# A change to a kernel

A Trainium2 kernel in raw Bass. Each change is traced through the code before it is run; then its result is given, and at the end why.

## The inputs

From the reference program:

~~~python
D_MODEL = 1024
BATCH = 1
SEQ = 512
DEPTH = 2
CTX_LEN = 256
GRID_W = 64
Q_BLOCK = 128
ROPE_THETA = 10000.0
EPS = 1e-6
F_GROUPS = 4
F_GROUP_DIM = 128
F_WIDTH = F_GROUPS * F_GROUP_DIM
MLA_HEADS = 8
MLA_Q_RANK = 256
MLA_KV_RANK = 256
MLA_NOPE_DIM = 64
MLA_ROPE_DIM = 32
MLA_QK_DIM = MLA_NOPE_DIM + MLA_ROPE_DIM
MLA_V_DIM = 64
MLA_WIDTH = MLA_HEADS * MLA_V_DIM
GQA_HEADS = 8
GQA_KV_HEADS = 2
GQA_GROUP = GQA_HEADS // GQA_KV_HEADS
GQA_HEAD_DIM = 64
GQA_WIDTH = GQA_HEADS * GQA_HEAD_DIM
GQA_KV_WIDTH = GQA_KV_HEADS * GQA_HEAD_DIM
N_BRANCHES = 3
D_FF = 4 * D_MODEL
N_MOD = 6
KV_COLS = MLA_KV_RANK + MLA_ROPE_DIM + 2 * GQA_KV_WIDTH
KV_SPLITS = (MLA_KV_RANK, MLA_KV_RANK + MLA_ROPE_DIM, MLA_KV_RANK + MLA_ROPE_DIM + GQA_KV_WIDTH)
REST_SPLITS = (F_WIDTH, F_WIDTH + MLA_Q_RANK, F_WIDTH + MLA_Q_RANK + GQA_WIDTH)
IN_COLS = KV_COLS + F_WIDTH + MLA_Q_RANK + GQA_WIDTH + N_BRANCHES * D_MODEL
HEAD_DIM = 64
N_A_LAYERS = DEPTH // 2
MEM_HEADS = 4
def setup_inputs(seed=0):
    out = dict(first_inputs(seed))
    for name, value in second_inputs(seed + 1).items():
        if name != "x":
            out[name + "_2"] = value
    return out
def setup_inputs(seed=0):
    import zlib
    import numpy as np
    out = dict(_drawn_inputs(seed))
    spreads = {}
    factors = {'ctx': 7.273,
     'b_ada': 4.072,
     'b_gate': 8.0,
     'mla_q_g': 8.0,
     'mla_kv_g': 8.0,
     'w_uq': 6.29,
     'w_uk': 6.879,
     'gqa_q_g': 8.0,
     'gqa_k_g': 8.0,
     'a_norm_2': 3.991,
     'a_q_norm_2': 8.0,
     'a_k_norm_2': 7.757,
     'a_lambda_q1_2': 3.689,
     'a_subln_2': 7.095,
     'kv_norm_2': 8.0,
     'b_norm_2': 8.0,
     'mem_norm_2': 8.0,
     'mem_q_norm_2': 8.0,
     'mem_k_norm_2': 8.0}
    for name, (base, spread) in spreads.items():
        noise = np.random.default_rng([zlib.crc32(name.encode()), seed]).standard_normal(out[name].shape)
        drawn = base * np.exp(spread * noise) if base else spread * noise
        out[name] = __import__('jax').numpy.asarray(drawn.astype(out[name].dtype))
    for name, factor in factors.items():
        out[name] = (out[name] * factor).astype(out[name].dtype)
    return out
~~~

## The kernel

This version passes the check below. Parts that the changes do not touch are left out, as marked.

~~~python
from collections import namedtuple
from contextlib import ExitStack, contextmanager
import itertools
from math import sqrt
import numpy as np
import concourse.bass as bass
from concourse import mybir
F32 = mybir.dt.float32
F32R = mybir.dt.float32r
I32 = mybir.dt.int32
ALU = mybir.AluOpType
ACT = mybir.ActivationFunctionType
AX_X = mybir.AxisListType.X
ds = bass.ds
P = 128
D = 1024
KD = D // P
S, M = 512, 256
T = S + M
XT, CT, NT = S // P, M // P, T // P
DEPTH = 2
# ... lines 22 to 34 left out
ALPHA = (2.0 * DEPTH) ** 0.25
# ... lines 36 to 52 left out
        self.sem, self.n = sem, 0
class Chain:
    def __init__(self, sem):
        self.sem, self.base, self.k = sem, 0, 0
    def link(self, eng, ins):
        self.k += 1
        ins.then_inc(self.sem, 1)
        eng.wait_ge(self.sem, self.base + self.k)
# ... lines 61 to 78 left out
def build(nc, A, out):
    ctx = ExitStack()
    with ctx:
# ... lines 82 to 89 left out
        def signal(name):
            return Signal(ctx.enter_context(nc.semaphore(name)))
# ... lines 92 to 99 left out
        U = placed("U", 34128)
        ident = sb("ident", P)
        rope = sb("rope", XT, 96)
        modc = sb("modc", DEPTH, 6 * KD, 2)
# ... lines 104 to 133 left out
        ps = ctx.enter_context(nc.psum_tensor("ps", [P, 8, 512], F32))
        x_d = nc.dram_tensor("x_scratch", (P, XT, D), F32).ap()
        hi_d = nc.dram_tensor("hi_scratch", (P, KD, T), F32).ap()
        mod_d = nc.dram_tensor("mod_scratch", (DEPTH, 2, 6 * D), F32).ap()
# ... lines 138 to 140 left out
        mm_done = signal("mm_done")
        evac_done = signal("evac_done")
# ... lines 143 to 151 left out
        root_ready = signal("root_ready")
        turn_done = signal("turn_done")
        turn_taken = signal("turn_taken")
        hi_ready = signal("hi_ready")
        ht_ready = signal("ht_ready")
        hi_stored = signal("hi_stored")
        dft_loaded = signal("dft_loaded")
        hi_back = signal("hi_back")
        scales_ready = signal("scales_ready")
        wo_loaded = signal("wo_loaded")
        g_loaded = signal("g_loaded")
        gb_loaded = signal("gb_loaded")
        gb_scaled = signal("gb_scaled")
        x_loaded = signal("x_loaded")
        ctx_loaded = signal("ctx_loaded")
        c_loaded = signal("c_loaded")
# ... lines 168 to 173 stand in the diff
        x_back = signal("x_back")
        st_ready = signal("st_ready")
        p_ready = signal("p_ready")
        p_rounded = signal("p_rounded")
        p_split = signal("p_split")
        pv_done = signal("pv_done")
        m_ready = signal("m_ready")
        m_taken = signal("m_taken")
        n_ready = signal("n_ready")
        n_taken = signal("n_taken")
        row_loaded = signal("row_loaded")
        j_ready = signal("j_ready")
        j_rounded = signal("j_rounded")
        j_split = signal("j_split")
        v_rounded = signal("v_rounded")
        v_split = signal("v_split")
# ... lines 190 to 203 left out
        credited = [mm_done, evac_done, act_done, dve_done, xn_ready, scores_ready, o_done]
        dve_chain = Chain(ctx.enter_context(nc.semaphore("dve_chain")))
# ... lines 206 to 219 left out
        def split_operand(src, hi, lo, n):
            with block() as b:
                @b.scalar
                def _(act):
                    for k in range(KD):
                        act.activation(hi[:, k, 0:n], src[:, k, 0:n], ACT.Copy).then_inc(act_done.sem, 1)
                @b.vector
                def _(dve):
                    for k in range(KD):
                        dve.wait_ge(act_done.sem, act_done.n + k + 1)
                        last = dve.tensor_tensor(lo[:, k, 0:n], src[:, k, 0:n], hi[:, k, 0:n].bitcast(F32), ALU.subtract)
                    dve_chain.link(dve, last)
# ... lines 232 to 237 left out
        def first_loads(sp, wait):
            if at_stream[0] < len(streams):
                _, _, issue = streams[at_stream[0]]
                for s in range(SLOTS):
                    wait(s)
                    for d in issue(sp, s, s):
                        d.then_inc(ring_full[s].sem, 16)
        def gemm(G, mms, evac, depth, split=None, join=True, ready=None, loads=None, macs=None, behind=None, between=None):
            n, parts, issue = streams[at_stream[0]]
            at_stream[0] += 1
            with block(join) as b:
                @b.sync
                def _(sp):
                    for i in range(n // 2 - 1):
                        for s in range(SLOTS):
                            if macs:
                                macs.sp(sp, i * 2 + s)
                            sp.wait_ge(mm_done.sem, i * (2 * G) + mm_done.n + (s + 1) * G)
                            for d in issue(sp, s, i * 2 + s + 2):
                                d.then_inc(ring_full[s].sem, 16)
                    def free(s):
                        if macs:
                            macs.sp(sp, n - 2 + s)
                        sp.wait_ge(mm_done.sem, mm_done.n + (n - 1 + s) * G)
                    if loads:
                        loads(sp, free)
                    else:
                        first_loads(sp, free)
                @b.tensor
                def _(pe):
                    def body(i):
                        for s in range(SLOTS):
                            pe.wait_ge(ring_full[s].sem, i * (16 * parts) + ring_full[s].n + 16 * parts)
                            for g in range(G):
# ... lines 272 to 289 left out
                                last.then_inc(mm_done.sem, 1)
# ... lines 291 to 324 left out
                        b.vector(splitter)
                    else:
                        b.gpsimd(splitter)
                    for s in range(SLOTS):
                        w_rounded[s].n += pieces * n // 2
                        w_split[s].n += pieces * n // 2
            for s in range(SLOTS):
                ring_full[s].n += 16 * parts * (n // 2)
            mm_done.n += n * G
            evac_done.n += n * G
        def loop(n, body):
            for i in range(n // 2):
                body(i)
        MODROW = U[0:2, 6 * D:8 * D]
        BIAS = view(8 * D, DEPTH, P)
        sil = stat[:, 16:32].rearrange("p (k c) -> p k c", c=2)
        def start():
# ... lines 342 to 353 stand in the diff
                def _(act):
                    cc = stat[:, 0:16].rearrange("p (k c) -> p k c", c=2)
# ... lines 356 to 361 stand in the diff
                def _(pool):
                    for sg in credited:
                        pool.sem_inc(sg.sem, CREDIT)
                @b.vector
                def _(dve):
                    dve.memset(cst[:, 0:1], EPS)
                    dve.memset(cst[:, 1:2], 1.0)
                    for i in range(2):
                        for j in range(2):
                            dve.memset(pick[:, i, j:j + 1], 1.0 if i == j else 0.0)
# ... lines 372 to 378 stand in the diff
                    pe.wait_ge(bias_loaded.sem, 48)
                    for l in range(DEPTH):
                        last = pe.transpose(ps[:, 7, l * 6 * KD:(l + 1) * 6 * KD], BIAS[0:6 * KD, l, :],
                                            ident[0:6 * KD, 0:6 * KD])
                    last.then_inc(bias_turned.sem, 1)
                    pe.wait_ge(sil_ready.sem, 1)
                @b.vector
                def _(dve):
                    dve.wait_ge(bias_turned.sem, 1)
                    turned = ps[:, 7, 0:DEPTH * 6 * KD].rearrange("p (l j) -> p l j", l=DEPTH)
                    for c in range(2):
# ... lines 390 to 409 stand in the diff
                @b.vector
                def _(dve):
                    dve.wait_ge(mod_turned.sem, 1)
                    m = modc[:, 0, 0:2 * KD, :]
                    dve.tensor_tensor(m, m, ps[:, 7, 0:4 * KD].rearrange("p (a b) -> p a b", b=2),
                                      ALU.add).then_inc(mod_ready.sem, 1)
        MAC_W = [view(30144 + i * 1024, 2, 512) for i in range(2)]
        MAC_ACC = view(32192, 2, 512)
        MAC_ROW = view(33216, 512)
        class Macs:
            done = 0
            def __init__(self, units, conds, bank, first=0):
                self.units, self.conds, self.bank, self.first = units, conds, bank, first
                self.base = Macs.done
                Macs.done += len(units)
                self.rows = {u: sum(p % 3 == 2 for _, p, _ in units[:u]) for u in range(len(units) + 1)}
                self.row_base = mac_stored.n // 16
# ... lines 427 to 436 left out
            def sp(self, sp, slot_index):
# ... lines 438 to 446 left out
                if u is not None:
                    l, part, half = self.units[u]
                    if part % 3 == 2:
                        col = part * D + half * 512
                        sp.wait_ge(mac_stored.sem, 16 * (self.row_base + self.rows[u]))
                        for r in range(2):
                            sp.dma_start(MAC_ROW[r:r + 1, :], A["b_ada"][l:l + 1, col:col + 512]).then_inc(mac_bias.sem, 16)
# ... lines 454 to 518 left out
                def _(sp):
                    with nc.allow_non_contiguous_dma("columns of small parameters"):
                        for part in range(2):
                            sp.dma_start(bgate[:, part, :], A["b_gate"][l].rearrange("(j p) -> p j", p=P)).then_inc(loaded.sem, 16)
                        sp.dma_start(gcol[:, 0:2], A["mla_kv_g"][l].rearrange("(j p) -> p j", p=P)).then_inc(loaded.sem, 16)
                        sp.dma_start(gcol[:, 2:4], A["mla_q_g"][l].rearrange("(j p) -> p j", p=P)).then_inc(loaded.sem, 16)
                    sp.dma_start(grow[:, 0, :], A["gqa_q_g"][l].partition_broadcast(P)).then_inc(loaded.sem, 16)
                    sp.dma_start(grow[:, 1, :], A["gqa_k_g"][l].partition_broadcast(P)).then_inc(loaded.sem, 16)
                    sp.wait_ge(loaded.sem, loaded.n + 96)
# ... lines 528 to 545 left out
        Pass = namedtuple("Pass", "xn turned taken hi ht var root")
# ... lines 547 to 553 left out
        def spread(dve, p, t, eps, j, square=False):
# ... lines 555 to 562 left out
            dve.wait_ge(root_ready.sem, p.root + j + 1)
# ... lines 564 to 567 left out
        def root(act, p, t, j):
            act.wait_ge(var_ready.sem, p.var + j + 1)
            act.activation(ROOT[:, t:t + 1], RSTD[:, t:t + 1], ACT.Sqrt).then_inc(root_ready.sem, 1)
# ... lines 571 to 574 left out
        def turn_tile(pe, p, n, xn, bank):
            pe.wait_ge(xn_ready.sem, p.xn + n + 1)
            if n >= 2:
                pe.wait_ge(turn_taken.sem, p.taken + n - 1)
            for k in range(KD):
                last = pe.transpose(ps[:, bank + k // 4, k % 4 * P:(k % 4 + 1) * P], xn[:, k * P:(k + 1) * P], ident[:, :])
            last.then_inc(turn_done.sem, 1)
        def place_tile(act, p, l, part, t, bank):
# ... lines 583 to 591 left out
            act.activation(HT_HI[:, :, tokens], HT[:, :, tokens], ACT.Copy).then_inc(hi_ready.sem, 1)
        def gain_tile(act, p, n, t, bank):
# ... lines 594 to 600 left out
            act.activation(HT_HI[:, :, tokens], HT[:, :, tokens], ACT.Copy).then_inc(hi_ready.sem, 1)
        def rest_tile(pool, p, t, n=None):
            tokens = slice(t * P, (t + 1) * P)
            pool.wait_ge(hi_ready.sem, p.hi + (t if n is None else n) + 1)
            pool.tensor_tensor(HT_LO[:, :, tokens], HT[:, :, tokens], HT_HI[:, :, tokens].bitcast(F32),
                               ALU.subtract).then_inc(ht_ready.sem, 1)
        def store_hi(sp, p):
            sp.wait_ge(hi_ready.sem, p.hi + NT)
            sp.dma_start(hi_d, HT_HI[:, :, :].bitcast(F32)).then_inc(hi_stored.sem, 16)
        XNS = view(0, NT, D)
        def first_ht():
            p = tile_pass(NT, NT)
            with block(False) as b:
                @b.vector
                def _(dve):
                    for t in range(NT):
                        if t == 0:
                            dve.wait_ge(x_loaded.sem, 16)
                        if t == XT:
                            dve.wait_ge(ctx_loaded.sem, 16)
# ... lines 621 to 631 stand in the diff
                def _(sp):
# ... lines 633 to 639 stand in the diff
                    act.wait_ge(mod_ready.sem, 1)
                    for t in range(NT):
                        place_tile(act, p, 0, 0, t, 2 * (t % 2))
                @b.gpsimd
                def _(pool):
                    for t in range(NT):
                        rest_tile(pool, p, t)
            loaded.n += 96
            hi_stored.n += 16
            return p
        HT_HI = rounded_view("ht_hi", "U", at_ot, KD, T)
        PROJECT_W = [rounded_view(f"project_w_hi{s}", "U", at_xn + D + s * KD * 320, KD * 320) for s in range(SLOTS)]
        def project(nt, width, col, dst, join=True, ready=None, macs=None):
            def mms(s, g, d):
                tokens = slice(g * P, (g + 1) * P)
                return [(4 + d, width, [p for k in range(KD) for p in parts(HT_HI[:, k, tokens], HT_LO[:, k, tokens],
                                                                           *weight_parts(s, PROJECT_W, width, k, 0, width))])]
            def evac(b, n):
                @b.scalar
                def _(act):
                    def body(i):
                        for s in range(2):
                            for g in range(nt):
                                d = s * nt + g
                                act.wait_ge(mm_done.sem, i * (2 * nt) + mm_done.n + d + 1)
                                act.activation(dst[:, g, ds(i * (2 * width) + col + s * width, width)],
                                               ps[:, 4 + d % 4, 0:width], ACT.Copy).then_inc(evac_done.sem, 1)
                    loop(n, body)
# ... lines 668 to 674 left out
        def fourier_loads(now):
            sp = nc.sync
            sp.wait_ge(xn_ready.sem, now.xn + NT)
# ... lines 678 to 681 left out
        def fourier(nt):
# ... lines 683 to 688 left out
            with block() as b:
                @b.sync
                def _(sp):
                    sp.wait_ge(hi_stored.sem, hi_stored.n)
                @b.tensor
                def _(pe):
                    def sums(i):
                        t0, n, toks, step, f = groups[i]
                        for trig in range(2):
# ... lines 698 to 704 left out
                            last.then_inc(mm_done.sem, 1)
                    def transform(i):
# ... lines 707 to 711 left out
                        last.then_inc(mm_done.sem, 1)
# ... lines 713 to 721 left out
                def _(act):
                    def sums(i):
                        t0, n, toks, step, f = groups[i]
                        half = toks // 2
                        for trig in range(2):
                            src, to = ps[:, 2 * (i % 2) + trig], AB[i % 2][:, trig]
                            act.wait_ge(mm_done.sem, mm_done.n + sums_at(i, trig))
                            act.activation(to[:, 0:half + 1], src[:, 0:half + 1], ACT.Copy, scale=sqrt(step))
                            act.activation(to[:, half + 1:toks], src[:, half - 1:0:-1], ACT.Copy,
                                           scale=(1 - 2 * trig) * sqrt(step)).then_inc(evac_done.sem, 1)
                    def transform(i):
                        t0, n, toks, step, f = groups[i]
                        act.wait_ge(mm_done.sem, mm_done.n + transform_at(i))
                        act.activation(FT[:, f, t0 * P:t0 * P + toks], ps[:, 4 + i % 2, 0:toks],
                                       ACT.Copy).then_inc(evac_done.sem, 1)
# ... lines 737 to 746 left out
            mm_done.n += 3 * N
# ... lines 748 to 819 left out
        def transposes(jobs, stores=()):
            with block() as b:
                @b.tensor
                def _(pe):
                    for n, (srcs, evs) in enumerate(jobs):
                        pe.wait_ge(evac_done.sem, evac_done.n + n - 3)
                        for i, src in enumerate(srcs):
                            w = src.shape[1]
                            last = pe.transpose(ps[0:w, 2 * (n % 4) + i // 4, (i % 4) * P:(i % 4 + 1) * P], src,
                                                ident[:, :])
                        last.then_inc(mm_done.sem, 1)
                @b.scalar
                def _(act):
                    for n, (srcs, evs) in enumerate(jobs):
                        act.wait_ge(mm_done.sem, mm_done.n + n + 1)
                        if before := sum(a < n and a % 2 == n % 2 for a, _, _ in stores):
                            act.wait_ge(tile_stored[n % 2].sem, tile_stored[n % 2].n + 16 * before)
                        for dst, (r0, r1), (c0, c1), gain in evs:
                            src = ps[r0:r1, 2 * (n % 4):2 * (n % 4) + 2, :].rearrange("p a b -> p (a b)")[:, c0:c1]
                            last = (act.activation(dst, src, ACT.Copy) if gain is None
                                    else act.activation(dst, src, ACT.Copy, scale=gain) if isinstance(gain, float)
# ... lines 841 to 843 left out
                def _(sp):
                    for after, dram, sbuf in stores:
                        sp.wait_ge(evac_done.sem, evac_done.n + after + 1)
                        sp.dma_start(dram, sbuf).then_inc(tile_stored[after % 2].sem, 16)
                    if stores:
                        for i in range(2):
                            sp.wait_ge(tile_stored[i].sem, tile_stored[i].n + 16 * sum(a % 2 == i for a, _, _ in stores))
            mm_done.n += len(jobs)
# ... lines 852 to 865 left out
        def up(nt, nq):
# ... lines 867 to 877 left out
            with block(False) as b:
                @b.tensor
                def _(pe):
                    for s in range(2):
                        pe.wait_ge(ring_full[s].sem, ring_full[s].n + 16 * parts)
                    for g, (pairs, cols, _, _) in enumerate(groups):
                        pe.wait_ge(evac_done.sem, evac_done.n + g - 7)
                        for k, (lhsT, rhs) in enumerate(pairs):
                            last = pe.matmul(ps[:, g % 8, 0:cols], lhsT, rhs, start=(k == 0), stop=(k == 1))
                        last.then_inc(mm_done.sem, 1)
                @b.scalar
                def _(act):
                    for g, (pairs, cols, dst, gain) in enumerate(groups):
                        act.wait_ge(mm_done.sem, mm_done.n + g + 1)
                        src = ps[:, g % 8, 0:cols]
                        if len(dst.shape) == 3:
                            src = src.rearrange("p (h d) -> p h d", d=NOPE)
                        (act.activation(dst, src, ACT.Copy) if gain is None else
                         act.activation(dst, src, ACT.Copy, scale=gain)).then_inc(evac_done.sem, 1)
                @b.sync
                def _(sp):
                    sp.wait_ge(mm_done.sem, mm_done.n + len(groups))
                    for d in streams[at_stream[0]][2](sp, 0, 0):
                        d.then_inc(ring_full[0].sem, 16)
# ... lines 902 to 919 left out
                def _(pool):
                    kr = P1[:, 0:nt, KR_COL:KR_COL + ROT]
                    for h in range(H):
                        last = pool.tensor_copy(KF[:, 0:nt, h, NOPE:QK], kr)
                    last.then_inc(ones_ready.sem, 1)
# ... lines 925 to 928 left out
            mm_done.n += len(groups)
# ... lines 930 to 953 left out
        def attend(l, nq):
# ... lines 955 to 1005 left out
            v_mm, v_evac = mm_done.n, evac_done.n
# ... lines 1007 to 1009 left out
            with block(False) as b:
                @b.sync
                def _(sp):
                    for h in range(HEADS):
                        past(sp, n_taken, nt_0, h + 1)
                        sp.dma_start(row(h)[:, 0:nq * P].rearrange("a (t q) -> a t q", q=P).bitcast(F32),
                                     NMT[0:nq, :].bitcast(F32)).then_inc(row_loaded.sem, 16)
                        if H < h <= H + 4:
                            past(sp, pv_done, pv_0, H * UH)
                            hi_again(sp, 2 * (h - H - 1))
                @b.tensor
                def _(pe):
                    def piece(h, i):
                        n = piece_at[h] + i
                        past(pe, j_split, js_0, n)
                        for what, tiles, at in piece_parts(h, i):
                            for t in tiles:
                                src = q_cols(h, t) if what == "q" else k_cols(h, t)
                                c = at + t % XT * P
                                last = pe.transpose(ps[0:QK if mla(h) else HD, 4, c:c + P], src, ident[:, :])
# ... lines 1030 to 1047 left out
                    def maxima_turned(h):
                        past(pe, m_taken, mt_0, (h + 1) * MM)
                        pe.transpose(ps[0:nq, 0, 0:P], NM[:, h % 2, 0:nq], ident[:, :]).then_inc(n_ready.sem, 1)
# ... lines 1051 to 1087 left out
                    def up_values(t):
# ... lines 1089 to 1092 left out
                        last.then_inc(mm_done.sem, 1)
# ... lines 1094 to 1112 left out
                def _(act):
                    def piece(h, i):
# ... lines 1115 to 1117 left out
                        for what, tiles, at in piece_parts(h, i):
# ... lines 1119 to 1121 left out
                            last = act.activation(dst[0:w, c0:c1], src, ACT.Copy)
                            if not mla(h):
                                again = KL[kbuf(h)][0:HD] if what == "k" else QH[h % HB][HD:P]
                                last = act.activation(again[:, c0:c1], src, ACT.Copy)
                        last.then_inc(j_rounded.sem, 1)
                    def exponentials(g):
# ... lines 1128 to 1135 left out
                        act.activation(PH[g % PB][:, :], PF[g % PB], ACT.Copy).then_inc(p_rounded.sem, 1)
# ... lines 1137 to 1146 left out
                    for n, (kind, h, i) in enumerate(prologue):
                        if kind == "piece":
                            piece(h, i)
                        if (t := value_tile(n)) is not None:
                            past(act, mm_done, v_mm, t + 1)
                            act.activation(VF[:, t, :], ps[:, 5 + t % 3, :], ACT.Copy).then_inc(evac_done.sem, 1)
# ... lines 1153 to 1275 left out
            for sg in (mm_done, evac_done):
# ... lines 1277 to 1303 left out
        def gated(l, nq, macs):
# ... lines 1305 to 1315 left out
            def evac(b, n):
                @b.scalar
                def _(act):
                    def body(i):
                        for s in range(2):
                            for g in range(G):
                                br, (c0, c1) = g % 3, halves[g // 3]
                                act.wait_ge(mm_done.sem, i * (2 * G) + mm_done.n + s * G + g + 1)
                                act.activation(SIG[br][:, 0:c1 - c0], ps[:, 2 * br, 0:c1 - c0], ACT.Sigmoid,
                                               bias=bgate[:, g // 3, ds(i * 2 + s + br * KD, 1)]).then_inc(act_done.sem, 1)
                    loop(n, body)
# ... lines 1327 to 1385 left out
        def mix_norm(l, nq, G, macs):
# ... lines 1387 to 1393 left out
            with block(False) as b:
                @b.tensor
                def _(pe):
                    for i, (t, h) in enumerate(order):
# ... lines 1398 to 1414 left out
                        if h == 0 and t >= 2:
                            turn_tile(pe, p, t - 2, mix_xn(l, t - 2), mix_turn_bank(l, t - 2))
# ... lines 1417 to 1454 left out
                def _(act):
                    act.wait_ge(mixed.sem, mixed_now)
                    act.wait_ge(ring_full[1].sem, ring_full[1].n + 16)
                    for q in range(W_PIECES // 2):
                        two = slice(q * 2 * WN // W_PIECES, (q + 1) * 2 * WN // W_PIECES)
                        act.activation(W_HI[1][:, two], ring[1][:, two], ACT.Copy).then_inc(w_rounded[1].sem, 1)
                    for t in range(nq):
# ... lines 1462 to 1465 left out
                        root(act, p, t, 2 * t)
                        root(act, p, t, 2 * t + 1)
# ... lines 1468 to 1512 left out
        def w2_chunk(sp, l, s, c, halves=1):
# ... lines 1514 to 1518 left out
        def mlp(l, nq, mix, wo_done_at):
# ... lines 1520 to 1529 left out
            h_ready, h_taken, a_ready = mm_done, evac_done, dve_done
# ... lines 1531 to 1534 left out
            more = l + 1 < DEPTH
# ... lines 1536 to 1548 left out
            with block(False) as b:
                @b.sync
                def _(sp):
# ... lines 1552 to 1570 left out
                    first_loads(sp, lambda s: sp.wait_ge(z_ready.sem, z_ready.n + LAST * Z))
# ... lines 1572 to 1575 left out
                    def _(sp):
                        sp.dma_start(x_d, X[:, 0:XT, :]).then_inc(x_stored.sem, 16)
                @b.tensor
                def _(pe):
                    def hidden(c):
                        w = W1 if c else W2
                        pe.wait_ge(split[w].sem, split[w].n + c)
                        for g in range(groups(c)):
                            f, (c0, c1) = g % CH, halves_of(c)[g // CH]
                            if c == 0 and g in late:
                                turn_tile(pe, mix, late[g], mix_xn(l, late[g]), mix_turn_bank(l, late[g]))
# ... lines 1587 to 1626 left out
                    for n, t in enumerate(mem):
                        turn_tile(pe, p, n, X[:, t, :], 2 * n)
# ... lines 1629 to 1634 left out
                    for z in range(Z):
                        if z >= 4:
                            output(z, (LAST - 1) * Z, [(LAST - 1, W2), (LAST, W1)])
                        if z % 2 == 0 and z >= 4:
                            turn_tile(pe, p, first + z // 2 - 2, xn, 2 * (z // 2 % 2))
                    for t in range(nq - 2, nq):
                        turn_tile(pe, p, first + t, xn, 2 * (t % 2))
                placed_at = {2: 2, 3: 3} if l else late
                @b.scalar
                def _(act):
# ... lines 1645 to 1649 left out
                    def round_(s, n, w=slice(0, WN)):
# ... lines 1651 to 1654 left out
                        act.activation(W_HI[s][:, w], ring[s][:, w], ACT.Copy).then_inc(rounded[s].sem, 1)
                    for c in range(CHUNKS):
                        if c == 4 and not more:
                            second_turns(act)
                        if c == 5:
                            for n, t in enumerate(mem):
                                root(act, p, t, n)
# ... lines 1662 to 1682 left out
                    for t in range(nq):
                        if t >= 2:
                            placed(t - 2)
                        root(act, p, t, first + 2 * t)
                        root(act, p, t, first + 2 * t + 1)
# ... lines 1688 to 1693 left out
                        else:
                            act.activation(xn, X[:, t, :], ACT.Copy, scale=RSTD[:, t:t + 1]).then_inc(xn_ready.sem, 1)
# ... lines 1696 to 1755 left out
                def _(pool):
                    for t in late.values():
                        rest_tile(pool, mix, t)
                    for n, t in enumerate(mem):
                        rest_tile(pool, p, t, n)
                    for t in range(nq):
                        rest_tile(pool, p, t, first + t)
# ... lines 1763 to 1868 left out
        def project2(tiles, width, src, dst, w_hi=None, join=True, ready=None, bank=0, behind=None, beside=None,
# ... lines 1870 to 1880 left out
            def evac(b, n):
                @b.scalar
                def _(act):
                    def body(i):
                        for s in range(2):
                            for g in range(n0):
# ... lines 1887 to 1889 left out
                                act.wait_ge(mm_done.sem, i * (2 * n0) + mm_done.n + d + 1)
                                act.activation(dst[:, g, ds(i * (2 * width) + s * width, width)],
                                               ps[:, bank + d % 4, 0:width], ACT.Copy).then_inc(evac_done.sem, 1)
# ... lines 1893 to 1895 left out
        def features(tiles, src, dst, func, w_hi, by="vector", beside=None, hi=None, lo=None, scale=1.0, join=True, gain=None,
# ... lines 1897 to 1900 left out
            def evac(b, n):
                @b.scalar
                def _(act):
                    for g in range(2 * tiles):
                        if beside:
                            beside(act, g)
                        act.wait_ge(mm_done.sem, mm_done.n + g + 1)
                        if hi:
                            act.activation(dst[:, g, :], ps[:, g % 4, :], func, scale=scale)
                            act.activation(hi[g][:, :], ps[:, g % 4, :], func, scale=scale).then_inc(evac_done.sem, 1)
                        else:
                            act.activation(dst[:, g, :], ps[:, g % 4, :], func).then_inc(evac_done.sem, 1)
                if hi:
                    @b.gpsimd
                    def _(pool):
                        for g in range(2 * tiles):
                            pool.wait_ge(evac_done.sem, evac_done.n + g + 1)
                            pool.tensor_tensor(lo[:, g, :], dst[:, g, :], hi[g][:, :].bitcast(F32), ALU.subtract)
# ... lines 1919 to 1927 left out
        class HeadNorms:
# ... lines 1929 to 1948 left out
            def root(self, act):
                act.wait_ge(var_ready.sem, self.var)
                act.activation(ROOT[:, 0:self.count], RS[:, 0:self.count], ACT.Sqrt).then_inc(root_ready.sem, 1)
# ... lines 1952 to 1977 left out
        class Out:
# ... lines 1979 to 1991 left out
            def round(self, act, i):
                act.wait_ge(ring_full[i].sem, self.full[i] + 16)
                for k in self.order:
                    act.activation(OUT_W[self.l][i][k][:, :], slot(i, KD, 512)[:, k, :], ACT.Copy).then_inc(w_rounded[i].sem, 1)
# ... lines 1996 to 2000 left out
            def products(self, pe, i, t, k):
# ... lines 2002 to 2006 left out
                if k == self.order[-1]:
                    last.then_inc(mm_done.sem, 1)
# ... lines 2009 to 2015 left out
            def finish(self, which, banks_read, entry=None):
                with block(entry is None) as b:
                    @b.sync
                    def _(sp):
                        first_loads(sp, lambda i: sp.wait_ge(mm_done.sem, mm_done.n + (i + 1) * XT))
                    @b.scalar
                    def _(act):
                        self.round(act, 1)
                    @b.tensor
                    def _(pe):
                        self.first(pe, which)
                        banks_read(pe)
                        pe.wait_ge(w_split[1].sem, self.split[1] + KD)
                        for t in range(XT):
                            for k in self.order:
                                self.products(pe, 1, t, k)
                            if entry and t >= 2:
                                entry.turn(pe, t - 2)
                    @b.vector
                    def _(dve):
                        self.rest(dve, 1)
                        for i in range(2):
                            for t in range(XT):
                                dve.wait_ge(mm_done.sem, mm_done.n + i * XT + t + 1)
# ... lines 2040 to 2048 left out
                mm_done.n += 2 * XT
        class Entry:
# ... lines 2051 to 2059 left out
            def turn(self, pe, t):
                turn_tile(pe, self.p, t, self.source(t), self.bank(t))
# ... lines 2062 to 2068 left out
            def place(self, act, t):
# ... lines 2070 to 2072 left out
                if t < XT:
                    first = B_FIRST[:, :, tokens], B_NEXT[:, :, tokens]
                    act.activation(first[0], four[0], ACT.Copy)
                    act.activation(first[1], four[1][:, 0:2, :], ACT.Copy)
                    act.activation(B_LAST[:, :, tokens], four[1][:, 2:4, :], ACT.Copy)
                    for i in range(2):
                        last = act.activation(HT[:, 4 * i:4 * i + 4, tokens], four[i], ACT.Copy)
# ... lines 2080 to 2101 left out
            def weights_rounded(self, act, q):
                act.wait_ge(w_scaled.sem, q + 1)
                c = slice(q * 768, (q + 1) * 768)
                act.activation(B_W[0][:, c], ring[0][:, c], ACT.Copy).then_inc(w_rounded[0].sem, 1)
# ... lines 2106 to 2141 left out
        def softmaxes(l, qm, out):
# ... lines 2143 to 2165 left out
            times = sorted(
# ... lines 2167 to 2177 left out
                [(ms_at[h] + 1, 5, "root", c, h) for h, c in enumerate(heads_done)] +
# ... lines 2179 to 2218 left out
            with block(False) as b:
# ... lines 2220 to 2231 left out
                def _(pe):
                    def piece(c, i):
                        n = 2 * c + i
                        past(pe, j_split, js_0, n)
                        for t in range(CT if i and jobs[c].mem else XT):
                            last = pe.transpose(ps[0:HD, 3, t * P:(t + 1) * P], k_cols(c, t) if i else q_cols(c, t), ident[:, :])
# ... lines 2238 to 2253 left out
                    def maxima_turned(c):
                        past(pe, m_taken, mt_0, max_at[c + 1])
                        pe.transpose(ps[0:XT, 0, 0:P], NM2[:, c % 2, :], ident[:, :]).then_inc(n_ready.sem, 1)
# ... lines 2257 to 2320 left out
                def _(act):
                    def piece(c, i):
# ... lines 2323 to 2325 left out
                        act.activation((kh if i else qh)[x][0:HD, 0:n], src, ACT.Copy)
                        again = kl[x][0:HD, 0:n] if i else qh[x][HD:P, 0:n]
                        act.activation(again, src, ACT.Copy).then_inc(j_rounded.sem, 1)
# ... lines 2329 to 2335 left out
                    def values_rounded(c):
# ... lines 2337 to 2339 left out
                        act.activation(hi, src, ACT.Copy).then_inc(v_rounded.sem, 1)
# ... lines 2341 to 2363 left out
                    for g in range(END):
# ... lines 2365 to 2367 left out
                        for kind, c, i in due(g, "piece", "v hi", "sums", "root"):
# ... lines 2369 to 2377 left out
                def _(dve):
# ... lines 2379 to 2435 left out
                    dve.wait_ge(mm_done.sem, mm_done.n)
# ... lines 2437 to 2722 left out
        def second_block():
            def ready(pe, g):
                if g == 0:
                    pe.wait_ge(z_taken.sem, z_taken.n)
                pe.wait_ge(ht_ready.sem, now.ht + CT + g + 1)
# ... lines 2728 to 2741 left out
            def beside(act, slot_index, g):
                if slot_index == 6 and g == 2:
                    differential.root(act)
# ... lines 2745 to 2761 left out
            features(3, split_b, K6, ACT.Copy, B_W, hi=K6H, lo=K6L, gain=2, join=False, ready=mem_placed)
# ... lines 2763 to 2773 left out
            def beside(act, g):
                if g == 1:
                    norms.root(act)
            heads_normed.n += 1
            features(3, split_b, Q6, ACT.Copy, B_W, beside=beside, hi=Q6H, lo=Q6L, scale=HD ** -0.5, gain=3, join=False,
# ... lines 2779 to 2784 left out
        def values_and_entry(entry):
# ... lines 2786 to 2795 left out
            def beside(act, slot_index, g):
                if slot_index == 1 and g == 3:
                    root(act, entry.p, XT + 1, XT + 1)
                    entry.place(act, XT)
            with block(False) as b:
                @b.scalar
                def _(act):
                    root(act, entry.p, 0, 0)
                    entry.weights_rounded(act, 0)
                    for t in range(1, XT):
                        entry.weights_rounded(act, t)
                        root(act, entry.p, t, t)
                        entry.place(act, t - 1)
                    root(act, entry.p, XT, XT)
                    entry.place(act, XT - 1)
                @b.gpsimd
                def _(pool):
                    entry.scaled(pool, 0)
                    for q in range(1, 4):
                        entry.scaled(pool, q)
                        entry.weights_rest(pool, q - 1)
                    entry.weights_rest(pool, 3)
                    for t in range(XT):
                        entry.rest(pool, t)
# ... lines 2820 to 2822 left out
                def _(act):
                    entry.place(act, XT + 1)
                @b.gpsimd
                def _(pool):
                    for t in range(XT, NT):
                        entry.rest(pool, t)
        def memory_and_queries(split_b, entry):
# ... lines 2830 to 2839 left out
            def evac(b, n):
                @b.scalar
                def _(act):
                    for s in range(2):
                        for g in range(4):
                            act.wait_ge(mm_done.sem, mm_done.n + s * 4 + g + 1)
                            dst = QM2[:, g, :] if s else MK[1][:, g % 2, g // 2 * 256:g // 2 * 256 + 256]
                            act.activation(dst, ps[:, g, 0:256], ACT.Copy).then_inc(evac_done.sem, 1)
# ... lines 2848 to 2856 left out
        def normed_heads(tiles, src, dst, w_hi, memory):
# ... lines 2858 to 2860 left out
                def _(dve):
                    dve.wait_ge(evac_done.sem, evac_done.n)
                    norms.squares(dve, range(2))
                    norms.means(dve)
                    norms.normed(dve)
                    norms.gained(dve)
                    dve.sem_inc(heads_normed.sem, 1)
            heads_normed.n += 1
            def beside(act, g):
                if g == 4:
                    norms.root(act)
            with block(False) as b:
                @b.scalar
                def _(act):
                    act.wait_ge(ring_full[0].sem, ring_full[0].n + 16)
                    for q in range(4):
                        piece = slice(q * tiles * 2 * P, (q + 1) * tiles * 2 * P)
                        act.activation(w_hi[0][:, piece], ring[0][:, piece], ACT.Copy).then_inc(w_rounded[0].sem, 1)
            features(tiles, src, dst, ACT.Silu, w_hi, ("rest", "gpsimd"), beside, join=False)
        stream(4, 1, columns(A["w_ada"][0], KD, 512))
        for l in range(DEPTH):
# ... lines 2882 to 2885 left out
        stream(8, 1, columns(A["a_w_in_2"][0], KD, 320))
        stream(2, 1, columns(A["mem_w_kv_2"][0], KD, 256))
        stream(2, 1, columns(A["a_w_in_2"][0], KD, 512, A_IN - D))
        stream(2, 1, columns(A["a_w_out_2"][0], KD, 512))
        def memory_issue(sp, s, load):
            if s == 0:
                return [sp.dma_start(slot(0, KD, 512), rows(A["mem_w_kv_2"][1]))]
            return [sp.dma_start(slot(1, KD, 256), rows(A["b_w_in_2"][0])[:, :, SB_H * HD:SB_H * HD + MEM_W])]
        stream(2, 1, columns(A["w_kv_shared_2"], KD, 384, SB_H * HD))
        stream(2, 1, columns(A["w_kv_shared_2"], KD, 384))
        stream(2, 1, memory_issue)
        stream(2, 1, columns(A["b_w_in_2"][0], KD, 384))
        stream(2, 1, columns(A["b_w_in_2"][0], KD, 512, B_IN - D))
        stream(2, 1, columns(A["b_w_out_2"][0], KD, 512))
        start()
        now = first_ht()
        for l in range(DEPTH):
# ... lines 2903 to 2908 stand in the diff
            fourier_loads(now)
            project(nq, REST // 4, KV_COLS, P1, False, macs=early)
            fourier(nq)
            latents(NT, nq)
            up(NT, nq)
            attend(l, nq)
            macs = Macs([(l, part, half) for part in (2, 3, 4, 5) for half in range(2)], 1 if last else 2, 7)
            G = gated(l, nq, macs)
            mix, wo_done_at = mix_norm(l, nq, G, macs)
            now = mlp(l, nq, mix, wo_done_at)
        second_block()
        with block() as b:
            @b.sync
            def _(sp):
                sp.dma_start(out.rearrange("a (t p) d -> p (a t) d", p=P), X[:, 0:XT, :]).then_inc(stored.sem, 16)
                sp.wait_ge(stored.sem, stored.n + 16)
def constants():
# ... lines 2926 to 2941 left out
    return {
# ... lines 2943 to 2945 left out
        "ident": np.eye(P, dtype=np.float32),
# ... lines 2947 to 2963 left out
~~~

## The check

Each version is built for the chip and then run in the instruction-level simulator with its race detector on. The run must end, and the outputs must be finite and agree with the reference within bounds. A version can fail by a data race, a semaphore race, a deadlock, NaN or inf, wrong values, a read of memory that it has not written, or a refusal by the build. The simulator fills memory that was never written with NaN and refuses most reads of bytes that still belong to an earlier tile.

## Change 1, to the kernel above

~~~diff
--- before.py
+++ after.py
@@ -168,6 +168,7 @@
         bias_loaded = signal("bias_loaded")
         sil_ready = signal("sil_ready")
         bias_turned = signal("bias_turned")
+        bias_taken = signal("bias_taken")
         mod_turned = signal("mod_turned")
         mod_ready = signal("mod_ready")
         x_stored = signal("x_stored")
@@ -342,12 +343,8 @@
             with block(False) as b:
                 @b.sync
                 def _(sp):
-                    sp.dma_start(ident[:, :], A["ident"]).then_inc(bias_loaded.sem, 16)
-                    for l in range(DEPTH):
-                        sp.dma_start(BIAS[0:6 * KD, l, :], A["b_ada"][l].rearrange("(j p) -> j p", p=P)
-                                     ).then_inc(bias_loaded.sem, 16)
+                    first_loads(sp, lambda s: None)
                     sp.dma_start(X[:, 0:XT, :], A["x"].rearrange("a (t p) d -> p (a t) d", p=P)).then_inc(x_loaded.sem, 16)
-                    first_loads(sp, lambda s: None)
                     sp.dma_start(X[:, XT:NT, :], A["ctx"].rearrange("a (t p) d -> p (a t) d", p=P)).then_inc(ctx_loaded.sem, 16)
                     sp.dma_start(rope[:, :, :], A["rope"].rearrange("(t p) c -> p t c", p=P)).then_inc(loaded.sem, 16)
                 @b.scalar
@@ -356,6 +353,10 @@
                     with nc.allow_non_contiguous_dma("columns of the conditionings"):
                         act.dma_start(cc[:, :, 0:1], A["c"].rearrange("a (k p) -> p k a", p=P)).then_inc(c_loaded.sem, 16)
                         act.dma_start(cc[:, :, 1:2], A["c_ctx"].rearrange("(k p a) -> p k a", p=P, a=1)).then_inc(c_loaded.sem, 16)
+                    act.dma_start(ident[:, :], A["ident"]).then_inc(bias_loaded.sem, 16)
+                    for l in range(DEPTH):
+                        act.dma_start(BIAS[0:6 * KD, l, :], A["b_ada"][l].rearrange("(j p) -> j p", p=P)
+                                      ).then_inc(bias_loaded.sem, 16)
                     act.wait_ge(c_loaded.sem, 32)
                     act.activation(stat[:, 16:32], stat[:, 0:16], ACT.Silu).then_inc(sil_ready.sem, 1)
                 @b.gpsimd
@@ -372,7 +373,7 @@
             loaded.n += 16
             for sg in credited:
                 sg.n += CREDIT
-        def ada_first():
+        def ada_first(p):
             with block(False) as b:
                 @b.tensor
                 def _(pe):
@@ -390,20 +391,26 @@
                         for part in range(6):
                             js = slice(part * KD, (part + 1) * KD)
                             last = dve.tensor_scalar(modc[:, :, js, c], turned[:, :, js], float(part % 3 == 1), None, ALU.add)
-                    dve_chain.link(dve, last)
+                    last.then_inc(bias_taken.sem, 1)
+                    dve.wait_ge(bias_taken.sem, 1)
             def mms(s, g, d):
                 return [(5 + d, 512, [(sil[:, k, :], slot(s, KD, 512)[:, k, :]) for k in range(KD)])]
             def evac(b, n):
-                @b.vector
-                def _(dve):
+                @b.scalar
+                def _(act):
                     for c in range(n):
-                        dve.wait_ge(mm_done.sem, mm_done.n + c + 1)
-                        dve.tensor_copy(MODROW[:, c * 512:(c + 1) * 512], ps[0:2, 5 + c % 2, :]).then_inc(evac_done.sem, 1)
+                        act.wait_ge(mm_done.sem, mm_done.n + c + 1)
+                        act.activation(MODROW[:, c * 512:(c + 1) * 512], ps[0:2, 5 + c % 2, :], ACT.Copy
+                                       ).then_inc(evac_done.sem, 1)
+                        if c < 3:
+                            root(act, p, 2 * c, 2 * c)
+                            root(act, p, 2 * c + 1, 2 * c + 1)
             gemm(1, mms, evac, 2, None, False)
             with block(False) as b:
                 @b.tensor
                 def _(pe):
                     pe.wait_ge(evac_done.sem, evac_done.n)
+                    pe.wait_ge(bias_taken.sem, 1)
                     for j in range(2 * KD):
                         t = pe.transpose(ps[:, 7, 2 * j:2 * j + 2], MODROW[:, j * P:(j + 1) * P], ident[0:2, 0:2])
                     t.then_inc(mod_turned.sem, 1)
@@ -621,11 +628,7 @@
                         spread(dve, p, t, EPS, t)
                         dve.tensor_scalar(XNS[:, t, :], X[:, t, :], MV[:, t, 0:1], RSTD[:, t:t + 1],
                                           ALU.subtract, ALU.mult).then_inc(xn_ready.sem, 1)
-                @b.scalar
-                def _(act):
-                    for t in range(NT):
-                        root(act, p, t, t)
-            ada_first()
+            ada_first(p)
             with block(False) as b:
                 small(0, b)
                 @b.sync
@@ -633,7 +636,7 @@
                     store_hi(sp, p)
                 @b.tensor
                 def _(pe):
-                    for t in range(NT):
+                    for t in range(2):
                         turn_tile(pe, p, t, XNS[:, t, :], 2 * (t % 2))
                 @b.scalar
                 def _(act):
@@ -2903,6 +2906,8 @@
             last = l == DEPTH - 1
             nq = XT if last else NT
             def ready(pe, g):
+                if l == 0 and g + 2 < NT:
+                    turn_tile(pe, now, g + 2, XNS[:, g + 2, :], 2 * (g % 2))
                 pe.wait_ge(ht_ready.sem, now.ht + g + 1)
             project(NT, KV_COLS // 2, 0, P1, False, ready)
             early = Macs([(1, part, half) for part in (0, 1) for half in range(2)], 2, 0) if l == 0 else None
~~~

### Trace

1. Hunks in order.
 - New signal `bias_taken`.
 - `start()`, sync: the `ident`/`BIAS` loads leave, and `first_loads` now comes before the `X` load.
 - `start()`, scalar: the three `bias_loaded` DMAs are issued after the two `c_loaded` DMAs.
 - `ada_first(p)`: the last bias add increments `bias_taken` instead of linking `dve_chain`. The evacuation of banks 5/6 to `MODROW` moves from VectorE to ScalarE, with `root` calls for c<3. PE waits for `bias_taken` before it writes bank 7.
 - `first_ht`: the scalar block of six `root` calls is removed, and PE turns only tiles 0 and 1 there.
 - Layer loop: `ready` turns tile g+2 when l==0 and g+2<6, into bank pairs 0-1 and 2-3.

2. Loads. `bias_loaded` still gets 3×16=48, and PE waits for 48 before it reads `BIAS` or `ident`. No wait precedes the moved DMAs on ScalarE. Silu still follows `act.wait_ge(c_loaded.sem, 32)`. `first_loads(sp, lambda s: None)` fills both `w_ada` slots on `ring_full`. `x_loaded` and `ctx_loaded` keep one DMA of 16 each. Every count is unchanged, and a DMA issued from ScalarE is an ordinary hardware-generated one.

3. `bias_taken`. It has one increment, by the last of twelve `tensor_scalar` ops on VectorE, and two waits for 1 (VectorE and PE). It is never cleared, so no other increment can meet the waits. The removed `dve_chain.link` dropped both an increment and its wait. `Chain.k` is counted at each link, so later links stay consistent, and the new wait on VectorE replaces the link's wait before the later `modc` add.

4. Bank 7: could PE overwrite the bias transposes while VectorE still reads them? Formerly VectorE's own `evac_done` ordered this. ScalarE's evacuations do not. `pe.wait_ge(bias_taken.sem, 1)` precedes the `MODROW` transposes into `ps[:, 7, ...]`. The Trainium skill's PSUM page says collisions count by bank and quadrant, and that the increment must sit on the engine instruction. It does, on the last reader of a strict FIFO queue. That is ordered.

5. New evacuation operands. `act.activation(MODROW[:, c*512:...], ps[0:2, 5+c%2, :], ACT.Copy)` reads 2 partitions of one fp32 bank and writes SBUF, which is legal. `MODROW` is U[6144:8192], c=3 ends at 8192, and `BIAS` begins at 8192. `XNS` is U[0:6144]. VectorE writing `XNS` and ScalarE writing `MODROW` therefore touch disjoint bytes. PE reads `MODROW` after all four `evac_done` counts.

6. Roots: is there a cycle of PE, ScalarE and VectorE? VectorE, tile 0: its variance goes out through `var_ready`, then it waits for `root_ready`, p.root+1. ScalarE reaches root 0 after `mm_done` +1 and the copy of chunk 0. That product needs `bias_loaded`, `sil_ready` (ScalarE, earlier), `ring_full` and GpSimd's `CREDIT` on `evac_done`, and nothing from VectorE.
 - c=0 takes roots 0, 1; c=1 takes 2, 3; c=2 takes 4, 5; c=3 takes none. Six in order match `spread`'s j=0..5.
 - Chunk 2 on bank 5 needs chunk 0's `evac_done`, which is incremented before root 0.
 - Sync loads chunks 2 and 3 after `mm_done` +1 and +2.
 - After tile 5 VectorE takes the bias adds, whose transposes PE finished long before. PE then passes `bias_taken`.
 Everything advances.

7. Turns. For n=2 in `ready(0)`: bank `2*(0%2)`=0, and `place_tile` for t=2 reads `2*(2%2)`=0. For n=3, g=1, both give 2. The last, g=3, n=5, gives 2 and 2. Inside `turn_tile` the waits are `xn_ready` p.xn+n+1 and `turn_taken` p.taken+n-1, so tile 2 waits until tile 0's banks are taken. `now` is the pass that `first_ht` returned, and `l==0` shuts the turns out of layer 1.

8. Do banks 0-3 meet the projection's banks? `project` uses `4 + d`, evacuated from `4 + d % 4`, hence 4-7. Bank 7's last modulation read by VectorE increments `mod_ready`. ScalarE waits for that before any placement, and `ready(0)` waits for `ht_ready` of tile 0, so it precedes the first product. `early` uses bank 0 only in the next projection. By then PE has needed evacuations that ScalarE issues after placing tile 5.

9. Deadlock through evacuation? ScalarE must place all six tiles before its projection evacuations. Products g=0..3 fill banks 4-7 with no evacuation of this call. Tile 5 is turned in `ready(3)`, before product 3. Product g=4 wants bank 4 back, and by then every turn has been issued, so ScalarE can finish placing and evacuate. It fits.

10. Deadlock through the weights? Product g=0 now precedes turn 3. If the split of the projection's weights were queued on ScalarE behind placements 3-5, or on GpSimd behind `rest_tile(3)`, PE would wait for ever. The printed fragment offers `b.vector(splitter)` or `b.gpsimd(splitter)`; which one `project` selects is left out. On VectorE nothing queued ahead waits for turns 2-5: its work ends at `mod_ready`. The printed lines show no cycle, but do not exclude one.

11. How often is `ready` called? If once per g and slot, turns 2-5 would repeat and add to `turn_done`. The calling lines are left out. The existing wait, `now.ht + g + 1`, is needed only on the first slot. This too stays open.

12. Sync engine: `store_hi` waits for all six `hi_ready` before sync reaches the projection. Do the turns need it? Both weight slots of that projection (two loads) are issued by `first_loads` inside the ada product, ahead of `store_hi`. PE and ScalarE therefore finish the placements without sync.

13. Lifetime of `XNS`: it is read longer now. `fourier_loads` waits for `xn_ready`, but sync reaches it after `free(1)`, `mm_done` +12, which follows every turn on PE. The evacuations into `P1` follow placement 5 on ScalarE. Overlap of `PROJECT_W` with `XNS` depends on the unprinted `at_xn`. In the former code, too, turns 2-5 came after `mod_ready`, without a printed wait against the splitter.

14. Weighing. Every printed dependency closes. The riskiest new access is the bank 7 overwrite, closed by `pe.wait_ge(bias_taken.sem, 1)`. The riskiest order is turn 3 after product 0, a deadlock only if an unseen splitter sits on GpSimd or ScalarE. The forecast is a pass, with deadlock as the main alternative.

Verdict before the run: it passes the check (chance of passing: 69 in 100).

### Result

The version passed the check. It also gave the right result on a Trainium2 chip.

## Why change 1 passed

A near version failed with a data race:

~~~text
PsumBankConflict: PSUM bank conflict (core 0): PE WRITE(ps) and the earlier DVE READ(ps) both use PSUM bank 7, partitions 0-31, and nothing orders them: the earlier instruction is DVE instruction #72 and engine PE is only synchronized with DVE instructions through #55.
Prior Instruction I-363 : DVE TensorScalarPtr out=[dt.float32@modc_set+81:[[192, 128], [96, 2], [2, 8]]] in=[dt.float32@ps_set+3624:[[4096, 128], [48, 2], [1, 8]], 0] op0=AluOpType.add reverse0=False op1=AluOpType.bypass reverse1=False apply_transpose=False is_tensor_scalar_addr=False is_scalar_tensor_tensor=False is_tensor_tensor_scan=False negate_second_output=False  update:S[dve_chain]++1
[cut]
~~~

From that version to this one:

~~~diff
--- before.py
+++ after.py
@@ -169,4 +169,5 @@
         sil_ready = signal("sil_ready")
         bias_turned = signal("bias_turned")
+        bias_taken = signal("bias_taken")
         mod_turned = signal("mod_turned")
         mod_ready = signal("mod_ready")
@@ -391,5 +392,6 @@
                             js = slice(part * KD, (part + 1) * KD)
                             last = dve.tensor_scalar(modc[:, :, js, c], turned[:, :, js], float(part % 3 == 1), None, ALU.add)
-                    dve_chain.link(dve, last)
+                    last.then_inc(bias_taken.sem, 1)
+                    dve.wait_ge(bias_taken.sem, 1)
             def mms(s, g, d):
                 return [(5 + d, 512, [(sil[:, k, :], slot(s, KD, 512)[:, k, :]) for k in range(KD)])]
@@ -409,4 +411,5 @@
                 def _(pe):
                     pe.wait_ge(evac_done.sem, evac_done.n)
+                    pe.wait_ge(bias_taken.sem, 1)
                     for j in range(2 * KD):
                         t = pe.transpose(ps[:, 7, 2 * j:2 * j + 2], MODROW[:, j * P:(j + 1) * P], ident[0:2, 0:2])
~~~

The place most easily broken is PSUM bank 7. VectorE reads the transposed biases there (`turned`), and PE later writes the `MODROW` transposes over the first 32 of those 96 columns. Before the change VectorE also evacuated the ada products. Its `evac_done` increments came from copies queued behind those reads, so `pe.wait_ge(evac_done.sem, evac_done.n)` covered them too. With the copies on ScalarE, that count says nothing about VectorE's bias reads: it follows only the variances that ScalarE's `root` calls wait for.

`last.then_inc(bias_taken.sem, 1)` and `pe.wait_ge(bias_taken.sem, 1)` restore the order. The increment sits on the last of twelve adds.

The near version lacks both lines and keeps `dve_chain.link(dve, last)`, whose wait is on VectorE alone. Its message names exactly that pair. The earlier read is I-363, which updates `dve_chain`. Its input offset 3624 is 7 × 512 + 40, and its output offset 81 is 40 × 2 + 1, so it is part 5, c = 1: the final add. PE was synchronized only through DVE #55, and the read is #72.

The deciding rule comes from the message and the Trainium skill's PSUM page: two engines must be ordered per bank and quadrant.

The trace in hindsight. The forecast was right. Step 4 decided it: it said that ScalarE's evacuations no longer order VectorE's bias reads, and closed the overwrite with the `bias_taken` wait that the near version lacks. Step 3 counted the adds correctly: 2 × 6 = 12.

Steps 10 and 11 rested on left-out lines: which engine splits the projection's weights, and how often `ready` is called. The passing run settles that neither stops this kernel or corrupts its output. Step 13's possible overlap of `PROJECT_W` with `XNS` depended on the unprinted `at_xn`; the race detector reported nothing there.

To carry over. When a PSUM evacuation moves to another engine, list the earlier reads of the old engine that its completion count also ordered. Check that each later PE write to those banks is ordered after the last such read, as here by a wait on an increment attached to it.
